# A change to a kernel

A Trainium2 kernel in raw Bass for eight cores. Each change is traced through the code before it is run; then its result is given, and at the end why.

## The inputs

From the reference program:

~~~python
D_MODEL = 1024
BATCH = 8
SEQ = 2048
DEPTH = 1
CHUNK = 64
D_RNN = D_MODEL // 2
RNN_BLOCKS = 8
RNN_BLOCK_W = D_RNN // RNN_BLOCKS
RNN_CONV_W = 4
RG_C = 8.0
ATT_HEAD_DIM = 64
D_ATT = D_MODEL // 2
N_ATT_HEADS = D_ATT // ATT_HEAD_DIM
LOOKBACK = 8
BAND = (LOOKBACK + 1) * CHUNK
REL_CLIP = 128
D_MIX = D_RNN + D_ATT
D_IN = 2 * D_RNN + 3 * D_ATT
D_FF = 2816
FFN_CONV_W = 3
EPS = 1e-6
ADA_SCALE = 0.5
NEG_INF = -1e30
def setup_inputs(seed: int = 0) -> dict:
    key = jax.random.key(seed)
    ks = jax.random.split(key, 24)
    f32 = jnp.float32
    nrm = lambda k, shape, s: jax.random.normal(k, shape, f32) * s
    u = jax.random.uniform(ks[12], (DEPTH, D_RNN), f32, 0.9, 0.999)
    return {
        "x": nrm(ks[0], (BATCH, SEQ, D_MODEL), 1.0),
        "c": nrm(ks[1], (BATCH, D_MODEL), 1.0),
        "ada_w": nrm(ks[2], (DEPTH, D_MODEL, 6 * D_MODEL), ADA_SCALE * D_MODEL ** -0.5),
        "ada_b": nrm(ks[3], (DEPTH, 6 * D_MODEL), 0.02),
        "norm1_g": 1.0 + nrm(ks[4], (DEPTH, D_MODEL), 0.02),
        "w_in": nrm(ks[5], (DEPTH, D_MODEL, D_IN), D_MODEL ** -0.5),
        "rnn_conv_w": nrm(ks[6], (DEPTH, RNN_CONV_W, D_RNN), RNN_CONV_W ** -0.5),
        "rnn_conv_b": nrm(ks[7], (DEPTH, D_RNN), 0.02),
        "rg_wa": nrm(ks[8], (DEPTH, RNN_BLOCKS, RNN_BLOCK_W, RNN_BLOCK_W), RNN_BLOCK_W ** -0.5),
        "rg_ba": nrm(ks[9], (DEPTH, D_RNN), 0.02),
        "rg_wx": nrm(ks[10], (DEPTH, RNN_BLOCKS, RNN_BLOCK_W, RNN_BLOCK_W), RNN_BLOCK_W ** -0.5),
        "rg_bx": nrm(ks[11], (DEPTH, D_RNN), 0.02),
        "rg_lambda": jnp.log(u) - jnp.log1p(-u),
        "rel_bias": nrm(ks[13], (DEPTH, N_ATT_HEADS, 2 * REL_CLIP + 1), 0.5),
        "w_out": nrm(ks[14], (DEPTH, D_MIX, D_MODEL), D_MIX ** -0.5),
        "norm2_g": 1.0 + nrm(ks[15], (DEPTH, D_MODEL), 0.02),
        "w_up": nrm(ks[16], (DEPTH, D_MODEL, 2 * D_FF), D_MODEL ** -0.5),
        "ffn_conv_w": nrm(ks[17], (DEPTH, FFN_CONV_W, 2 * D_FF), FFN_CONV_W ** -0.5),
        "ffn_conv_b": nrm(ks[18], (DEPTH, 2 * D_FF), 0.02),
        "w_down": nrm(ks[19], (DEPTH, D_FF, D_MODEL), D_FF ** -0.5),
        "final_g": 1.0 + nrm(ks[20], (D_MODEL,), 0.02),
    }
~~~

## The kernel

This version passes the check below. Parts that the changes do not touch are left out, as marked.

~~~python
import contextlib
import numpy as np
import concourse.bass as bass
import concourse.mybir as mybir
from concourse.bass_utils import run_bass_kernel_spmd
F32 = mybir.dt.float32
BF16 = mybir.dt.bfloat16
ALU = mybir.AluOpType
AF = mybir.ActivationFunctionType
S = 2048
D = 1024
NCORE = 8
# ... lines 13 to 24 stand in the diff
        IP_OUT[_T] = ("gl_out", _T - 15)
    else:
        _n = sum(1 for _k in range(_T + 1) if _k % 2 == _T % 2 and not 16 <= _k < 32)
        IP_OUT[_T] = ("ip_act" if _T % 2 == 0 else "ip_dve", _n)
TR = {0: (0, 1), 1: (0, 3), 2: (0, 5), 3: (0, 7), 4: (0, 7), 5: (2, 7), 6: (4, 7), 7: (6, 7)}
STEPS = []
for _c in range(4):
    for _qt in range(4):
        _js = [4] + [_j for _j in (0, 1, 2, 3, 5, 6, 7) if 4 * _qt - 4 + _j >= 0]
# ... lines 34 to 58 stand in the diff
        self.sems = sems
        self.passed = {}
    def wait_ge(self, name, count):
        if count > self.passed.get(name, 0):
            self.passed[name] = count
            self.h.wait_ge(self.sems[name], count)
def build_program():
    nc = bass.Bass("TRN2", target_bir_lowering=False)
    def din(name, shape):
        return nc.dram_tensor(name, list(shape), F32, kind="ExternalInput").ap()
    xT = din("xT", [D, S])
# ... lines 70 to 84 left out
    ident = din("ident", [128, 128])
    w_out = din("w_out", [D, D])
    w_up = din("w_up", [D, 2 * DFF])
    fcw = din("fcw", [128, 44 * 3])
# ... lines 89 to 98 stand in the diff
        nbytes = int(np.prod(shape[1:])) * (4 if dt == F32 else 2)
        if at is None:
            at = off[0]
            off[0] += (nbytes + 31) // 32 * 32
            assert off[0] <= SB_END, (name, off[0])
        return nc.alloc_sbuf_tensor_at(name, list(shape), dt, offset=at)
    prm = alloc("prm", [128, 576], F32)
    pc = [0]
    def pslot(n):
        pc[0] += n
        assert pc[0] <= 576
        return prm[:, pc[0] - n:pc[0]]
# ... lines 111 to 115 left out
    p_nfg = pslot(8)
    p_gm1 = pslot(8)
    p_gm2 = pslot(8)
    p_cw = pslot(16)
    p_cb = pslot(4)
    p_ba = pslot(4)
    p_bx = pslot(4)
    p_lam = pslot(4)
    p_cl = pslot(4)
    p_cl2 = pslot(4)
    p_tmp = pslot(8)
# ... lines 127 to 134 stand in the diff
    ones_bf = alloc("ones_bf", [128, 128], BF16)
    ident_bf = alloc("ident_bf", [128, 128], BF16)
    wabd = alloc("wabd", [128, 512], BF16)
    wxbd = alloc("wxbd", [128, 512], BF16)
    Etab = alloc("Etab", [128, 8, 640], BF16)
    STAGE0 = off[0]
    xfull = alloc("xfull", [128, 8, 2048], F32)
    xrp = alloc("xrp", [128, 4, 2056], BF16, at=STAGE0)
    gg = alloc("gg", [128, 4, 2048], BF16, at=STAGE0 + 16448)
# ... lines 144 to 151 stand in the diff
    t_acc = alloc("t_acc", [128, 1024], F32)
    t_xcb = alloc("t_xcb", [128, 1024], BF16)
    t_A = alloc("t_A", [128, 1024], F32)
    t_B = [alloc("t_B%d" % i, [128, 1024], F32) for i in range(2)]
    t_C = alloc("t_C", [128, 1024], F32)
    t_D = alloc("t_D", [128, 1024], F32)
    rstd = alloc("rstd", [128, 2048], F32, at=TMP0)
    sqb = [alloc("sqb%d" % i, [128, 2048], BF16, at=TMP0 + 8192 + 4096 * i) for i in range(2)]
    wring = [alloc("wring%d" % i, [128, 8, 512], BF16) for i in range(3)]
# ... lines 161 to 178 stand in the diff
    def bank(i, n=512, c0=0):
        return psum[:, i * 512 + c0:i * 512 + c0 + n]
    def cols(t):
        return slice(t * 512, (t + 1) * 512)
    def geom(k):
# ... lines 184 to 186 left out
        ob = 2 if (c * 4 + qt) % 2 == 0 else 6
        return c, qt, idx == 0, idx == nj - 1, 4 * qt - 4 + j, tlo * 64, (thi - tlo + 1) * 64, (tlo - 2 * j + 8) * 64, sb, ob
    def sp_program(h, sem):
        e = Lane(h, sem)
        h.dma_start(out=p_c, in_=cT[:, :]).then_inc(sem["c_in"], 16)
        for dst, src in ((p_adab, ada_bT), (p_n1g, n1g), (p_cw, cw), (p_cb, cb), (p_ba, rba), (p_bx, rbx), (p_lam, rlam),
                         (p_n2g, n2g), (p_nfg, nfg), (p_fcw, fcw), (p_fcb, fcb)):
# ... lines 194 to 225 stand in the diff
            if n >= 3:
                kind, i = PIECES[n - 3]
                if kind == "ada":
                    e.wait_ge("mod_mm", i + 1)
                else:
                    e.wait_ge("ip_mm", 16 * (i + 1))
# ... lines 232 to 305 stand in the diff
                for kc in range(8):
                    mm = h.matmul(bank(MODB, 1, i * 4 + jj), w[:, kc, jj * 128:(jj + 1) * 128], c_bf[:, kc:kc + 1], start=kc == 0, stop=kc == 7)
            mm.then_inc(sem["mod_mm"], 1)
        e.wait_ge("init", 1)
        for kc in range(8):
            e.wait_ge("n1_sq", kc + 1)
            for t in range(4):
                mm = h.matmul(bank(4 + t), ones_bf[:], sqb[kc % 2][:, cols(t)], start=kc == 0, stop=kc == 7)
            mm.then_inc(sem["n1_mm"], 1)
            if kc % 2 == 1:
                mod_piece(kc // 2)
        def ip_tile(T):
# ... lines 318 to 325 left out
            for kc in range(8):
                if p < 4:
                    mm = h.matmul(bank(T % 3), w[:, kc, mc * 128:(mc + 1) * 128], hy[:, kc, cols(t)], start=kc == 0, stop=kc == 7)
                else:
                    mm = h.matmul(bank(T % 3), hy[:, kc, T % 16 * 128:(T % 16 + 1) * 128], w[:, kc, :], start=kc == 0, stop=kc == 7)
            mm.then_inc(sem["ip_mm"], 1)
# ... lines 332 to 335 left out
        for u in range(32):
            q, j = u // 4, u // 8
            if u % 4 == 1:
                e.wait_ge("rg_dve", 8 * q + 3)
                if q >= 1:
                    e.wait_ge("rg_act", 6 * (q - 1) + 3)
                for t in range(2):
                    mm = h.matmul(bank(4 + t), wabd[:, j * 128:(j + 1) * 128], t_xcb[:, cols(t)], start=True, stop=True)
                mm.then_inc(sem["rg_mm"], 1)
                for t in range(2):
                    mm = h.matmul(bank(6 + t), wxbd[:, j * 128:(j + 1) * 128], t_xcb[:, cols(t)], start=True, stop=True)
# ... lines 347 to 354 stand in the diff
                for T in (77, 78, 79):
                    e.wait_ge(*IP_OUT[T])
                e.wait_ge("idn", 16)
                e.wait_ge("etb_dve", 16)
            elif k == 1:
                e.wait_ge("rg_act", 6 * 7 + 3)
            else:
                e.wait_ge("at_p", k - 1)
# ... lines 363 to 366 left out
            for x in range(2):
                mm = h.matmul(bank(sb + x, n), ident_bf[:], Etab[:, 2 * c + x, d0:d0 + n], start=False, stop=True)
            mm.then_inc(sem["at_s"], 1)
        def values(k):
            c, qt, first, last, kb, t0, n, d0, sb, ob = geom(k)
# ... lines 372 to 375 left out
            elif first and g >= 2:
                e.wait_ge("at_y", g - 1)
# ... lines 378 to 382 left out
            for x in range(2):
                pr = slice(x * 64, (x + 1) * 64)
                mm = h.matmul(psum[pr, (ob + 1) * 512 + t0:(ob + 1) * 512 + t0 + n], ones_bf[:, 0:64], p[:, x, 0:n], start=first, stop=last)
            mm.then_inc(sem["at_o"], 1)
        for k in range(NP + 1):
            if k < NP:
# ... lines 389 to 460 stand in the diff
        h.activation(p_tmp, p_c, AF.Tanh, scale=0.5).then_inc(sem["pre_act"], 1)
        e.wait_ge("prm", 16 * 11)
        h.activation(p_cl, p_lam, AF.Exp, scale=-1.0).then_inc(sem["pre_act"], 1)
        e.wait_ge("pre_act", 2)
        h.activation(p_cl, p_cl, AF.Ln, bias=1.0).then_inc(sem["pre_act"], 1)
        for kc in range(8):
# ... lines 467 to 469 left out
            h.activation(sqb[kc % 2][:], xfull[:, kc, :], AF.Square).then_inc(sem["n1_sq"], 1)
        e.wait_ge("n1_mm", 8)
        h.activation(rstd[:], psum[:, 2048:4096], AF.Ln, bias=EPS, scale=1.0 / D).then_inc(sem["n1_rstd"], 1)
        e.wait_ge("n1_rstd", 1)
        h.activation(rstd[:], rstd[:], AF.Exp, scale=-0.5).then_inc(sem["n1_rstd"], 1)
        for kc in range(8):
# ... lines 476 to 500 left out
        for u in range(32):
            q, j, ph = u // 4, u // 8, u % 4
            c0 = q % 2 * 1024
            if ph == 0:
# ... lines 505 to 509 left out
                h.activation(t_acc[:], xrp[:, j, 8 + c0:8 + c0 + 1024], AF.Identity, bias=p_cb[:, j:j + 1],
                             scale=p_cw[:, j * 4 + 3:j * 4 + 4]).then_inc(sem["rg_act"], 1)
            elif ph == 1:
# ... lines 513 to 517 left out
                h.activation(t_C[:], psum[:, 3072:4096], AF.Tanh, bias=p_bx[:, j:j + 1], scale=0.5).then_inc(sem["rg_act"], 1)
                e.wait_ge("rg_act", 6 * q + 2)
                h.activation(t_B[q % 2][:], t_A[:], AF.Exp, bias=p_cl2[:, j:j + 1], scale=p_cl2[:, j:j + 1]).then_inc(sem["rg_act"], 1)
                h.activation(t_A[:], t_A[:], AF.Exp, bias=p_cl[:, j:j + 1], scale=p_cl[:, j:j + 1]).then_inc(sem["rg_act"], 1)
            elif ph == 2:
                e.wait_ge("rg_act", 6 * q + 4)
                h.activation(t_B[q % 2][:], t_B[q % 2][:], AF.Sqrt, bias=1.0 / 16, scale=-1.0 / 16).then_inc(sem["rg_act"], 1)
            ip_tile(16 + 2 * u)
            ip_tile(17 + 2 * u)
        for k in range(NP):
            c, qt, first, last, kb, t0, n, d0, sb, ob = geom(k)
            e.wait_ge("at_s", k + 1)
# ... lines 530 to 621 stand in the diff
        h.scalar_tensor_tensor(p_tmp, p_tmp, 1.0, p_c, ALU.add, ALU.mult).then_inc(sem["pre_dve"], 1)
        e.wait_ge("pre_dve", 1)
        h.tensor_scalar(c_bf[:], p_tmp, 0.5, None, ALU.mult).then_inc(sem["pre_dve"], 1)
        e.wait_ge("prm", 16 * 11)
        e.wait_ge("pre_act", 3)
        h.tensor_scalar(p_cl2, p_cl, -8.0, None, ALU.mult).then_inc(sem["pre_dve"], 1)
        h.tensor_scalar(p_ba, p_ba, 0.5, None, ALU.mult).then_inc(sem["pre_dve"], 1)
        h.tensor_scalar(p_bx, p_bx, 0.5, None, ALU.mult).then_inc(sem["pre_dve"], 1)
        h.tensor_scalar(p_cl, p_cl, -4.0, None, ALU.mult).then_inc(sem["pre_dve"], 1)
        def mod_piece(i):
            e.wait_ge("mod_mm", i + 1)
            h.tensor_tensor(p_mod[:, i * 4:(i + 1) * 4], bank(MODB, 4, i * 4), p_adab[:, i * 4:(i + 1) * 4], ALU.add).then_inc(sem["mod_dve"], 1)
# ... lines 634 to 639 left out
        for kc in range(8):
# ... lines 641 to 666 left out
        for u in range(32):
            q, j, ph = u // 4, u // 8, u % 4
            c0 = q % 2 * 1024
# ... lines 670 to 674 left out
                h.scalar_tensor_tensor(t_acc[:], xrp[:, j, 5 + c0:5 + c0 + 1024], cwj[0], t_acc[:], ALU.mult, ALU.add).then_inc(sem["rg_dve"], 1)
                e.wait_ge("rg_dve", 8 * q + 1)
                h.scalar_tensor_tensor(t_acc[:], xrp[:, j, 6 + c0:6 + c0 + 1024], cwj[1], t_acc[:], ALU.mult, ALU.add).then_inc(sem["rg_dve"], 1)
                e.wait_ge("rg_dve", 8 * q + 2)
                e.wait_ge("rg_mm", 2 * q)
                h.scalar_tensor_tensor(t_xcb[:], xrp[:, j, 7 + c0:7 + c0 + 1024], cwj[2], t_acc[:], ALU.mult, ALU.add).then_inc(sem["rg_dve"], 1)
            elif ph == 2:
                e.wait_ge("rg_dve", 8 * q + 3)
                e.wait_ge("rg_act", 6 * q + 3)
                h.scalar_tensor_tensor(t_C[:], t_C[:], 1.0, t_xcb[:], ALU.add, ALU.mult).then_inc(sem["rg_dve"], 1)
                e.wait_ge("rg_act", 6 * q + 6)
                e.wait_ge("rg_dve", 8 * q + 4)
                h.tensor_tensor(t_C[:], t_C[:], t_B[q % 2][:], ALU.mult).then_inc(sem["rg_dve"], 1)
                e.wait_ge("rg_dve", 8 * q + 5)
                h.tensor_tensor_scan(t_D[:], t_A[:], t_C[:], p_carry[:, j:j + 1], ALU.mult, ALU.add).then_inc(sem["rg_dve"], 1)
                e.wait_ge("rg_dve", 8 * q + 6)
                h.tensor_copy(p_carry[:, j:j + 1], t_D[:, 1023:1024]).then_inc(sem["rg_dve"], 1)
            elif ph == 3:
                e.wait_ge("rg_dve", 8 * q + 7)
                e.wait_ge("gl_out", 4 * j + 4)
# ... lines 695 to 707 stand in the diff
                g = c * 4 + qt
                e.wait_ge("at_o", k + 1)
                e.wait_ge("at_y", g)
                h.reciprocal(rden[:], bank(ob + 1)).then_inc(sem["at_r"], 1)
                e.wait_ge("at_r", g + 1)
# ... lines 713 to 779 stand in the diff
        @block.tensor
        def _(h):
            pe_program(h, sem)
# ... lines 783 to 851 left out
~~~

## The check

Each version is built for the chip and then run in the instruction-level simulator with its race detector on. The run must end, and the outputs must be finite and agree with the reference within bounds. A version can fail by a data race, a semaphore race, a deadlock, NaN or inf, wrong values, a read of memory that it has not written, or a refusal by the build. The simulator fills memory that was never written with NaN and refuses most reads of bytes that still belong to an earlier tile.

## Change 1, to the kernel above

~~~diff
--- before.py
+++ after.py
@@ -13,12 +13,12 @@
 DFF = 2816
 NFC = DFF // 128
 EPS = 1e-6
-NU = 5
-ND = 2
+NU = 4
 B0 = 16512
 SB_END = 229344
-PIECES = [("ada", i) for i in range(4)] + [("win", i) for i in range(5)] + [("ada", i) for i in range(4, 12)] + [("wout", i) for i in range(2)]
+PIECES = [("ada", i) for i in range(4)] + [("win", i) for i in range(5)] + [("wout", i) for i in range(2)]
 PIECE_AT = {p: n for n, p in enumerate(PIECES)}
+MOD_AT = {4 + 3 * i: 4 + i for i in range(8)}
 IP_OUT = {}
 for _T in range(80):
     if 16 <= _T < 32:
@@ -34,25 +34,22 @@
         for _i, _j in enumerate(_js):
             STEPS.append((_c, _qt, _i, _j, len(_js)))
 NP = len(STEPS)
-N2 = [("ld", 0)]
-for _k in range(8):
-    N2.append(("add", _k))
-    if _k >= 1:
-        N2.append(("st", _k - 1))
-N2 += [("st", 7), ("ld", 8), ("rstd", 1)] + [("h2", _k) for _k in range(8)]
-FIN0 = [("sq", 0)]
-for _k in range(1, 8):
-    FIN0 += [("sq", _k), ("st", _k - 1)]
-FIN0 += [("st", 7), ("rstd", 2)] + [("out", _k) for _k in range(8)] + [("ld", _k) for _k in range(8)] + [("add", _k) for _k in range(8)]
+OBANK = (4, 5, 0, 1, 2, 6)
+OLAST = {OBANK[o % 6]: o for o in range(32)}
+LAG = 11
+DTILE = [(m, t) for m in range(8) for t in range(2)] + [(m, t) for t in (2, 3) for m in range(8)]
+FIN = {18: [(0, m) for m in range(4)], 19: [(0, m) for m in range(4, 8)], 20: [(1, m) for m in range(4)],
+       21: [(1, m) for m in range(4, 8)], 27: [(2, m) for m in range(4)], 28: [(2, m) for m in range(4, 8)]}
+def up_count(n, half):
+    return 1 + n + 2 * half if n < 2 else 2 * n + half + 1
 SEMS = (["c_in", "prm", "init", "wab", "wxb", "idn", "etb", "etb_dve"] + ["x%d" % i for i in range(8)] + ["w%d" % i for i in range(3)]
         + ["pre_act", "pre_dve", "n1_sq", "n1_mm", "n1_rstd", "n1_stt", "n1_h", "mod_mm", "mod_dve", "gm1", "gm2"]
         + ["ip_mm", "ip_act", "ip_dve", "gl_sq", "gl_in", "gl_th", "gl_out", "pad", "rg_mm", "rg_act", "rg_dve"]
-        + ["at_s", "at_p", "at_o", "at_r", "at_y", "op_mm", "op_act", "op_dve"]
-        + ["u%d" % i for i in range(NU)] + ["d%d_%d" % (i, k) for i in range(ND) for k in range(3)]
-        + ["xa%d" % i for i in range(8)] + ["xb%d" % i for i in range(8)] + ["nx0", "nx1"]
-        + ["x2_add", "sq_act", "st_mm", "rstd_ln", "rstd", "nt_stt", "h2_act", "n2_add"]
-        + ["up_mm", "up_act", "up_dve", "silu", "gb_mul", "dn_mm", "dn_dve", "fin_act", "fin_pool", "fin_dve", "x2b_add"]
-        + ["oa%d" % i for i in range(8)] + ["ob%d" % i for i in range(8)])
+        + ["at_s", "at_p", "at_o", "at_r", "at_y", "op_mm", "op_dve"]
+        + ["u%d" % i for i in range(NU)] + ["a0", "a1"] + ["wd%d" % m for m in range(8)]
+        + [p + "%d" % t for p in ("xr", "xs", "xd", "ov") for t in range(4)]
+        + ["sq_act", "st_mm", "rstd_ln", "rstd", "nt_stt", "h2_act"]
+        + ["up_mm", "up_act", "up_dve", "silu", "gb_mul", "dn_mm", "dn_dve", "fin_act", "fin_pool", "fin_dve"])
 class Lane:
     def __init__(self, h, sems):
         self.h = h
@@ -89,10 +86,13 @@
     fcb = din("fcb", [128, 44])
     w_down = din("w_down", [DFF, D])
     outT = nc.dram_tensor("outT", [D, S], F32, kind="ExternalOutput").ap()
+    x2d = nc.dram_tensor("x2d", [D, S], F32, kind="Internal").ap()
     ada_v = ada_w.rearrange("(kc p) n -> p kc n", p=128)
     win_v = w_in.rearrange("(kc p) n -> p kc n", p=128)
     wout_v = w_out.rearrange("(kc p) n -> p kc n", p=128)
     wup_v = w_up.rearrange("(kc p) n -> p kc n", p=128)
+    x_v = xT.rearrange("(kc p) n -> p kc n", p=128)
+    x2_v = x2d.rearrange("(kc p) n -> p kc n", p=128)
     wdn_v = w_down.rearrange("(kc p) n -> p kc n", p=128)
     off = [B0]
     def alloc(name, shape, dt, at=None):
@@ -127,8 +127,6 @@
     p_fcw = pslot(132)
     p_fcb = pslot(44)
     p_carry = pslot(4)
-    p_hz = pslot(8)
-    p_halo = pslot(176)
     sh1, sc1, g1m = p_mod[:, 0:8], p_mod[:, 8:16], p_mod[:, 16:24]
     sh2, sc2, g2m = p_mod[:, 24:32], p_mod[:, 32:40], p_mod[:, 40:48]
     c_bf = alloc("c_bf", [128, 8], BF16)
@@ -144,8 +142,6 @@
     qs = alloc("qs", [128, 4, 2048], BF16, at=STAGE0 + 16448 + 16384)
     ks = alloc("ks", [128, 4, 2048], BF16, at=STAGE0 + 16448 + 32768)
     off[0] = STAGE0 + 16448 + 49152
-    DL0 = STAGE0 + 16448 + 16384
-    delta1 = alloc("delta1", [128, 8, 2048], BF16, at=DL0)
     hy = alloc("hy", [128, 8, 2048], BF16)
     vt = alloc("vt", [128, 16, 512], BF16)
     TMP0 = off[0]
@@ -161,18 +157,26 @@
     pbuf = [alloc("pbuf%d" % i, [128, 2, 512], BF16) for i in range(4)]
     gt = [alloc("gt%d" % i, [128, 512], F32) for i in range(2)]
     rden = alloc("rden", [128, 512], F32)
-    off[0] = STAGE0
-    h2b = [alloc("h2h%d" % i, [128, 8, 1024], BF16) for i in range(2)]
-    assert off[0] <= DL0
-    off[0] = DL0 + 32768
-    gbuf = alloc("gbuf", [128, NFC, 1024], BF16)
-    x2h = alloc("x2h", [128, 8, 1024], F32)
-    cacc = [alloc("cacc%d" % i, [128, 1024], F32) for i in range(4)]
-    uring = [alloc("uring%d" % i, [128, 8, 128], BF16) for i in range(NU)]
-    dring = [alloc("dring%d" % i, [128, NFC, 128], BF16) for i in range(ND)]
-    rstd2 = alloc("rstd2", [128, 1024], F32)
-    sq2 = [alloc("sq2_%d" % i, [128, 1024], BF16) for i in range(2)]
-    ntmp = [alloc("ntmp%d" % i, [128, 1024], F32) for i in range(2)]
+    aring = [alloc("aring%d" % i, [128, 8, 512], BF16) for i in range(2)]
+    XRP, GG, QS, HY, VT = STAGE0, STAGE0 + 16448, STAGE0 + 32832, STAGE0 + 65600, STAGE0 + 98368
+    YATT, TMP, WR = HY + 16384, VT + 16384, VT + 43008
+    W0 = STAGE0 - 12288
+    CA = WR + 24576 + 5632
+    uring = [alloc("uring%d" % i, [128, 8, 128], BF16, at=W0 + 2048 * i) for i in range(NU)]
+    h2 = [alloc("h2_%d" % t, [128, 8, 512], BF16, at=QS + 8192 * t) for t in range(4)]
+    xb = [alloc("xb%d" % t, [128, 8, 512], F32, at=a) for t, a in enumerate((HY, XRP, VT, CA + 8192))]
+    sq2 = [alloc("sq2_%d" % i, [128, 512], BF16, at=TMP + 1024 * i) for i in range(4)]
+    rstd2 = [alloc("rstd2_%d" % i, [128, 512], F32, at=TMP + 4096 + 2048 * i) for i in range(2)]
+    ntmp = [alloc("ntmp%d" % i, [128, 512], F32, at=TMP + 8192 + 2048 * i) for i in range(4)]
+    cg = [[alloc("cg%d_%d" % (i, k), [128, 1024], F32, at=CA + 8192 * i + 4096 * k) for k in range(2)] for i in range(2)]
+    cv = [alloc("cv%d" % k, [128, 1024], F32, at=CA + 16384 + 4096 * k) for k in range(2)]
+    assert CA + 24576 <= SB_END
+    GA = ([XRP + 4096 * i for i in range(4)] + [GG + 4096 * i for i in range(4)] + [YATT + 4096 * i for i in range(4)]
+          + [WR + 4096 * i for i in range(6)] + [W0 + 8192, TMP + 22016, TMP + 8192, TMP + 12288])
+    gbuf = [alloc("gbuf%d" % f, [128, 2048], BF16, at=a) for f, a in enumerate(GA)]
+    wd = [alloc("wd%d" % m, [128, NFC, 128], BF16, at=a)
+          for m, a in enumerate([TMP + 16384, WR + 24576] + [QS + 5632 * i for i in range(5)] + [W0])]
+    x2b = [alloc("x2b%d" % t, [128, 8, 512], F32, at=a) for t, a in enumerate((HY, VT, CA, HY))]
     psum = nc.alloc_psum_tensor("psum", [128, 4096], F32)
     psv = psum.rearrange("p (b n) -> p b n", n=512)
     MODB = 3
@@ -194,32 +198,47 @@
             h.dma_start(out=dst, in_=src[:, :]).then_inc(sem["prm"], 16)
         for kc in range(8):
             h.dma_start(out=xfull[:, kc, :], in_=xT[kc * 128:(kc + 1) * 128, :]).then_inc(sem["x%d" % kc], 16)
-        e.wait_ge("op_mm", 32)
-        for kc in range(8):
-            h.dma_start(out=x2h[:, kc, :], in_=xT[kc * 128:(kc + 1) * 128, 0:1024]).then_inc(sem["xa%d" % kc], 16)
-        for n in range(16):
-            if n < 2:
-                e.wait_ge("h2_act", 8)
-            elif n < 10:
-                e.wait_ge("sq_act", 7 + n)
+        for t in range(4):
+            if t == 0:
+                e.wait_ge("ip_mm", 80)
+            elif t == 1:
+                e.wait_ge("rg_dve", 64)
+            elif t == 2:
+                e.wait_ge("at_o", NP)
             else:
-                e.wait_ge("h2_act", n - 1)
-            kc = n % 8
-            h.dma_start(out=ntmp[n % 2][:], in_=xT[kc * 128:(kc + 1) * 128, 1024:2048]).then_inc(sem["nx%d" % (n % 2)], 16)
-        for m in range(8):
-            e.wait_ge("fin_pool", m + 1)
-            h.dma_start(out=outT[m * 128:(m + 1) * 128, 0:1024], in_=x2h[:, m, :]).then_inc(sem["oa%d" % m], 16)
-        for kc in range(8):
-            e.wait_ge("oa%d" % kc, 16)
-            h.dma_start(out=x2h[:, kc, :], in_=xT[kc * 128:(kc + 1) * 128, 1024:2048]).then_inc(sem["xb%d" % kc], 16)
-        for m in range(8):
-            if m % 3 == 2:
-                e.wait_ge("fin_pool", 9 + m // 3)
-            else:
-                e.wait_ge("fin_dve", m + 1 - (m + 1) // 3)
-            h.dma_start(out=outT[m * 128:(m + 1) * 128, 1024:2048], in_=x2h[:, m, :]).then_inc(sem["ob%d" % m], 16)
-        for m in range(8):
-            e.wait_ge("ob%d" % m, 16)
+                e.wait_ge("at_y", 16)
+                e.wait_ge("mod_mm", 12)
+            for k in (0, 4):
+                h.dma_start(out=xb[t][:, k:k + 4, :], in_=x_v[:, k:k + 4, cols(t)]).then_inc(sem["xr%d" % t], 16)
+        for t in range(4):
+            for k in (0, 4):
+                e.wait_ge("op_dve", 8 * t + k + 4)
+                h.dma_start(out=x2_v[:, k:k + 4, cols(t)], in_=xb[t][:, k:k + 4, :]).then_inc(sem["xs%d" % t], 16)
+        def load_x2(t):
+            e.wait_ge("xs%d" % t, 32)
+            for k in (0, 4):
+                h.dma_start(out=x2b[t][:, k:k + 4, :], in_=x2_v[:, k:k + 4, cols(t)]).then_inc(sem["xd%d" % t], 16)
+        e.wait_ge("nt_stt", 8)
+        load_x2(0)
+        e.wait_ge("xs2", 32)
+        e.wait_ge("nt_stt", 24)
+        load_x2(1)
+        e.wait_ge("gb_mul", 2 * NFC)
+        load_x2(2)
+        for t in range(4):
+            if t == 2:
+                e.wait_ge("ov0", 128)
+                load_x2(3)
+            for m in range(8):
+                if t < 3:
+                    e.wait_ge("fin_dve", 8 * t + m + 1)
+                elif m in (2, 5):
+                    e.wait_ge("fin_pool", 1 + m // 3)
+                else:
+                    e.wait_ge("fin_dve", 24 + m + 1 - (m + 1) // 3)
+                h.dma_start(out=outT[m * 128:(m + 1) * 128, cols(t)], in_=x2b[t][:, m, :]).then_inc(sem["ov%d" % t], 16)
+        for t in range(4):
+            e.wait_ge("ov%d" % t, 128)
     def pool_program(h, sem):
         e = Lane(h, sem)
         def piece(n):
@@ -232,74 +251,75 @@
             kind, i = PIECES[n]
             src = {"ada": ada_v, "win": win_v, "wout": wout_v}[kind]
             h.dma_start(out=wring[n % 3][:], in_=src[:, :, i * 512:(i + 1) * 512]).then_inc(sem["w%d" % (n % 3)], 16)
+        def late_ada(i):
+            if i >= 6:
+                e.wait_ge("mod_mm", i - 1)
+            h.dma_start(out=aring[i % 2][:], in_=ada_v[:, :, i * 512:(i + 1) * 512]).then_inc(sem["a%d" % (i % 2)], 16)
         piece(0)
         piece(1)
         h.dma_start(out=wabd[:], in_=wa_bd[:, :]).then_inc(sem["wab"], 16)
         h.dma_start(out=wxbd[:], in_=wx_bd[:, :]).then_inc(sem["wxb"], 16)
-        for n in range(2, 8):
+        for n in range(2, 7):
             piece(n)
+        late_ada(4)
+        late_ada(5)
+        piece(7)
         h.dma_start(out=ident_bf[:], in_=ident[:, :]).then_inc(sem["idn"], 16)
         h.dma_start(out=Etab[:], in_=tbias.rearrange("h p n -> p h n")).then_inc(sem["etb"], 16)
-        for n in range(8, len(PIECES)):
-            piece(n)
+        late_ada(6)
+        late_ada(7)
+        piece(8)
+        late_ada(8)
+        late_ada(9)
+        piece(9)
+        late_ada(10)
+        late_ada(11)
+        piece(10)
         def load_u(n):
-            f, part = n % (2 * NFC) // 2, n % 2
-            c0 = part * DFF + f * 128
+            c0 = n % 2 * DFF + n // 2 * 128
             if n >= NU:
-                e.wait_ge("up_mm", n - NU + 1)
+                e.wait_ge("up_mm", up_count(n - NU, 1))
             h.dma_start(out=uring[n % NU][:], in_=wup_v[:, :, c0:c0 + 128]).then_inc(sem["u%d" % (n % NU)], 16)
-        def load_d(n):
-            m = n % 8
-            if n >= ND:
-                e.wait_ge("dn_mm", 2 * (n - ND + 1))
-            for k, (ka, kb) in enumerate(((0, 8), (8, 16), (16, 22))):
-                h.dma_start(out=dring[n % ND][:, ka:kb, :], in_=wdn_v[:, ka:kb, m * 128:(m + 1) * 128]).then_inc(sem["d%d_%d" % (n % ND, k)], 16)
-        def gate_product(g):
-            n1 = 2 * g + 1
-            f = g % NFC
-            e.wait_ge("silu", g + 1)
-            e.wait_ge("up_dve", 5 * n1 + 5)
-            if g >= NFC:
-                e.wait_ge("dn_mm", 16)
-            h.tensor_tensor(gbuf[:, f, :], cacc[f % 2][:], cacc[2 + f % 2][:], ALU.mult).then_inc(sem["gb_mul"], 1)
-        def unit(u):
-            kind, m = u
-            if kind == "out":
-                e.wait_ge("fin_act", m + 1)
-                e.wait_ge("rstd", 3)
-                h.tensor_tensor(x2h[:, m, :], x2h[:, m, :], rstd2[:], ALU.mult).then_inc(sem["fin_pool"], 1)
-            elif kind == "add":
-                e.wait_ge("xb%d" % m, 16)
-                h.tensor_tensor(x2h[:, m, :], x2h[:, m, :], delta1[:, m, 1024:2048], ALU.add).then_inc(sem["x2b_add"], 1)
-        e.wait_ge("op_mm", 32)
+        def load_d(m):
+            h.dma_start(out=wd[m][:], in_=wdn_v[:, :, m * 128:(m + 1) * 128]).then_inc(sem["wd%d" % m], 16)
+        def gate_product(f, k):
+            e.wait_ge("silu", 2 * f + k + 1)
+            e.wait_ge("up_dve", 4 * (2 * f + 1) + 2 * k + 2)
+            if f < 4:
+                e.wait_ge("xs1", 32)
+            elif f == 20:
+                e.wait_ge("h2_act", 32)
+            h.tensor_tensor(gbuf[f][:, k * 1024:(k + 1) * 1024], cg[f % 2][k][:], cv[k][:], ALU.mult).then_inc(sem["gb_mul"], 1)
+        e.wait_ge("rg_dve", 64)
+        load_d(0)
+        e.wait_ge("at_s", NP)
         for n in range(NU):
             load_u(n)
-        load_d(0)
-        for hf in range(2):
-            for f in range(NFC):
-                for part in range(2):
-                    n = (hf * NFC + f) * 2 + part
-                    if 1 <= n <= 4 * NFC - NU:
-                        load_u(n + NU - 1)
-                    if part == 0 and f > 0:
-                        gate_product(hf * NFC + f - 1)
-                if hf == 1:
-                    for u in FIN0[2 * f:2 * f + 2]:
-                        unit(u)
-            gate_product(hf * NFC + NFC - 1)
-            for m in range(8):
-                if hf * 8 + m + 1 < 16:
-                    load_d(hf * 8 + m + 1)
-        for m in (2, 5):
-            e.wait_ge("fin_act", 9 + m // 3)
-            e.wait_ge("rstd", 4)
-            h.tensor_tensor(x2h[:, m, :], x2h[:, m, :], rstd2[:], ALU.mult).then_inc(sem["fin_pool"], 1)
+        e.wait_ge("at_o", NP)
+        load_d(1)
+        for n in range(2 * NFC):
+            if n + NU < 2 * NFC:
+                load_u(n + NU)
+            if n % 2 == 1:
+                gate_product(n // 2, 0)
+                gate_product(n // 2, 1)
+            if n == 2 * NFC - 2:
+                e.wait_ge("up_mm", 4 * NFC)
+                for m in range(2, 8):
+                    load_d(m)
+        for i in range(2):
+            e.wait_ge("fin_act", i + 1)
+            e.wait_ge("rstd", 8)
+            h.tensor_tensor(x2b[3][:, 2 + 3 * i, :], x2b[3][:, 2 + 3 * i, :], rstd2[1][:], ALU.mult).then_inc(sem["fin_pool"], 1)
     def pe_program(h, sem):
         e = Lane(h, sem)
         def mod_piece(i):
-            n = PIECE_AT["ada", i]
-            w = wring[n % 3]
-            e.wait_ge("w%d" % (n % 3), 16 * (n // 3 + 1))
+            if i < 4:
+                w = wring[i % 3]
+                e.wait_ge("w%d" % (i % 3), 16 * (i // 3 + 1))
+            else:
+                w = aring[i % 2]
+                e.wait_ge("a%d" % (i % 2), 16 * (i // 2 - 1))
             e.wait_ge("pre_dve", 2)
             e.wait_ge("mod_dve", i)
             for jj in range(4):
@@ -347,8 +367,8 @@
                 mm.then_inc(sem["rg_mm"], 1)
             ip_tile(16 + 2 * u)
             ip_tile(17 + 2 * u)
-        for i in range(4, 12):
-            mod_piece(i)
+            if u in MOD_AT:
+                mod_piece(MOD_AT[u])
         def scores(k):
             c, qt, first, last, kb, t0, n, d0, sb, ob = geom(k)
             if k == 0:
@@ -389,72 +409,84 @@
                 scores(k)
             if k >= 1:
                 values(k - 1)
+        def stats(q):
+            if q < 32:
+                t, m, b = q // 8, q % 8, 3 if q // 8 % 2 == 0 else 7
+                if m == 0 and t >= 2:
+                    e.wait_ge("rstd_ln", t - 1)
+            else:
+                m, t = DTILE[q - 32]
+                b = 4 + t
+            e.wait_ge("sq_act", q + 1)
+            h.matmul(bank(b), ones_bf[:], sq2[q % 4][:], start=m == 0, stop=m == 7).then_inc(sem["st_mm"], 1)
         e.wait_ge("rg_dve", 64)
-        e.wait_ge("at_y", 16)
+        e.wait_ge("at_p", NP)
         for o in range(32):
-            m, t = o // 4, o % 4
+            t, m = o // 8, o % 8
             n = PIECE_AT["wout", m // 4]
             e.wait_ge("w%d" % (n % 3), 16 * (n // 3 + 1))
-            if o >= 3:
-                e.wait_ge("op_act" if (o - 3) % 2 == 0 else "op_dve", (o - 3) // 2 + 1)
+            e.wait_ge("at_y", 13 + t)
+            if OBANK[o % 6] == 2:
+                e.wait_ge("at_y", 15)
+            elif OBANK[o % 6] == 6:
+                e.wait_ge("at_y", 16)
+            if o >= 6:
+                e.wait_ge("op_dve", o - 5)
             for kc in range(8):
                 y = gg[:, kc, cols(t)] if kc < 4 else hy[:, kc, cols(t)]
-                mm = h.matmul(bank((80 + o) % 3), wring[n % 3][:, kc, m % 4 * 128:(m % 4 + 1) * 128], y, start=kc == 0, stop=kc == 7)
+                mm = h.matmul(bank(OBANK[o % 6]), wring[n % 3][:, kc, m % 4 * 128:(m % 4 + 1) * 128], y, start=kc == 0, stop=kc == 7)
             mm.then_inc(sem["op_mm"], 1)
-        def stats(q, b0):
-            e.wait_ge("sq_act", q + 1)
-            for t in range(2):
-                mm = h.matmul(bank(b0 + t), ones_bf[:], sq2[q % 2][:, cols(t)], start=q % 8 == 0, stop=q % 8 == 7)
-            mm.then_inc(sem["st_mm"], 1)
-        e.wait_ge("op_act", 16)
-        e.wait_ge("op_dve", 16)
-        for kc in range(8):
-            stats(kc, 6)
-        for hf in range(2):
-            e.wait_ge("h2_act", 8 * (hf + 1))
-            for f in range(NFC):
-                for part in range(2):
-                    n = (hf * NFC + f) * 2 + part
-                    b0 = n % 3 * 2
-                    e.wait_ge("u%d" % (n % NU), 16 * (n // NU + 1))
-                    if n >= 3:
-                        e.wait_ge("up_dve", 5 * (n - 3) + 3)
-                    if n == 44:
-                        e.wait_ge("rstd_ln", 2)
-                    for t in range(2):
-                        for kc in range(8):
-                            mm = h.matmul(bank(b0 + t), uring[n % NU][:, kc, :], h2b[hf][:, kc, cols(t)], start=kc == 0, stop=kc == 7)
-                    mm.then_inc(sem["up_mm"], 1)
-                if hf == 1:
-                    for kind, m in FIN0[2 * f:2 * f + 2]:
-                        if kind == "st":
-                            e.wait_ge("dn_dve", 16)
-                            stats(16 + m, 6)
-            e.wait_ge("gb_mul", NFC * (hf + 1))
-            if hf == 1:
-                e.wait_ge("rstd_ln", 3)
-                e.wait_ge("x2b_add", 8)
-            for m in range(8):
-                for t in range(2):
-                    g = hf * 16 + m * 2 + t
-                    s = (hf * 8 + m) % ND
-                    if g >= 2:
-                        e.wait_ge("dn_dve", g - 1)
-                    for k in range(3):
-                        e.wait_ge("d%d_%d" % (s, k), 16 * ((hf * 8 + m) // ND + 1))
-                    for kc in range(NFC):
-                        mm = h.matmul(bank(6 + t), dring[s][:, kc, :], gbuf[:, kc, cols(t)], start=kc == 0, stop=kc == NFC - 1)
-                    mm.then_inc(sem["dn_mm"], 1)
-                    if hf == 0:
-                        for kind, k in N2[2 * g:2 * g + 2]:
-                            if kind == "st":
-                                e.wait_ge("up_dve", 5 * 41 + 3)
-                                stats(8 + k, 4)
-                if hf == 1 and m >= 1:
-                    e.wait_ge("up_dve", 5 * 86 + 3)
-                    stats(24 + m - 1, 4)
-            if hf == 1:
-                stats(31, 4)
+            if o >= 2:
+                stats(o - 2)
+        def up_part(n, t):
+            b = n % 2 * 4 + t
+            if t == 0:
+                e.wait_ge("u%d" % (n % NU), 16 * (n // NU + 1))
+            if n < 2:
+                e.wait_ge("h2_act", 8 * (t + 1))
+                if b in OLAST:
+                    e.wait_ge("op_dve", OLAST[b] + 1)
+                else:
+                    e.wait_ge("rstd_ln", 3 if b == 3 else 4)
+            elif t == 0:
+                e.wait_ge("up_dve", 4 * (n - 2) + 2)
+            else:
+                e.wait_ge("up_dve", 4 * (n - 2) + 4)
+            for kc in range(8):
+                mm = h.matmul(bank(b), uring[n % NU][:, kc, :], h2[t][:, kc, :], start=kc == 0, stop=kc == 7)
+            if t % 2 == 1:
+                mm.then_inc(sem["up_mm"], 1)
+        stats(30)
+        up_part(0, 0)
+        stats(31)
+        for n, t in ((0, 1), (0, 2), (1, 0), (1, 1), (1, 2), (0, 3), (1, 3)):
+            up_part(n, t)
+        for n in range(2, 2 * NFC):
+            for t in range(4):
+                up_part(n, t)
+        def down_part(d, ka, kb):
+            m, t = DTILE[d]
+            e.wait_ge("wd%d" % m, 16)
+            if d >= 4:
+                e.wait_ge("dn_dve", d - 3)
+            for kc in range(ka, kb):
+                mm = h.matmul(bank(d % 4), wd[m][:, kc, :], gbuf[kc][:, cols(t)], start=kc == 0, stop=kc == NFC - 1)
+            if kb == NFC:
+                mm.then_inc(sem["dn_mm"], 1)
+        e.wait_ge("up_dve", 4 * (2 * NFC - 2) + 4)
+        e.wait_ge("gb_mul", 2 * NFC - 2)
+        for d in range(4):
+            down_part(d, 0, NFC - 1)
+        e.wait_ge("gb_mul", 2 * NFC)
+        for d in range(4):
+            down_part(d, NFC - 1, NFC)
+        e.wait_ge("up_dve", 8 * NFC)
+        for d in range(4, 32):
+            down_part(d, 0, NFC)
+            for q in range(0 if d == 4 else d - 2, d - 1):
+                stats(32 + q)
+        stats(62)
+        stats(63)
     def act_program(h, sem):
         e = Lane(h, sem)
         e.wait_ge("c_in", 16)
@@ -530,92 +562,77 @@
             if k >= 4:
                 e.wait_ge("at_o", k - 3)
             h.activation(pbuf[k % 4][:, :, 0:n], psv[:, sb:sb + 2, 0:n], AF.Exp).then_inc(sem["at_p"], 1)
-        for o in range(0, 32, 2):
-            m, t = o // 4, o % 4
-            e.wait_ge("op_mm", o + 1)
-            e.wait_ge("mod_dve", 6)
-            h.activation(delta1[:, m, cols(t)], bank((80 + o) % 3), AF.Copy, scale=g1m[:, m:m + 1]).then_inc(sem["op_act"], 1)
         def square(q, src):
-            if q >= 2:
-                e.wait_ge("st_mm", q - 1)
-            h.activation(sq2[q % 2][:], src, AF.Square).then_inc(sem["sq_act"], 1)
-        def make_rstd(r, b0):
-            e.wait_ge("st_mm", 8 * (r + 1))
-            h.activation(rstd2[:], psum[:, b0 * 512:b0 * 512 + 1024], AF.Ln, bias=EPS, scale=1.0 / D).then_inc(sem["rstd_ln"], 1)
+            if q >= 4:
+                e.wait_ge("st_mm", q - 3)
+            h.activation(sq2[q % 4][:], src, AF.Square).then_inc(sem["sq_act"], 1)
+        def make_rstd(r, b, sums):
+            e.wait_ge("st_mm", sums)
+            if 2 <= r < 6:
+                e.wait_ge("nt_stt", 8 * (r - 1))
+            elif r >= 6:
+                e.wait_ge("fin_dve", 8 * (r - 5))
+            h.activation(rstd2[r % 2][:], bank(b), AF.Ln, bias=EPS, scale=1.0 / D).then_inc(sem["rstd_ln"], 1)
             e.wait_ge("rstd_ln", r + 1)
-            h.activation(rstd2[:], rstd2[:], AF.Exp, scale=-0.5).then_inc(sem["rstd"], 1)
-        def h2_block(hf, kc):
-            e.wait_ge("nt_stt", 8 * hf + kc + 1)
-            h.activation(h2b[hf][:, kc, :], ntmp[kc % 2][:], AF.Identity, bias=sh2[:, kc:kc + 1]).then_inc(sem["h2_act"], 1)
-        for kc in range(8):
-            e.wait_ge("x2_add", kc + 1)
-            square(kc, x2h[:, kc, :])
-        make_rstd(0, 6)
+            h.activation(rstd2[r % 2][:], rstd2[r % 2][:], AF.Exp, scale=-0.5).then_inc(sem["rstd"], 1)
+        def h2_item(i):
+            t, kc = i // 8, i % 8
+            e.wait_ge("nt_stt", i + 1)
+            h.activation(h2[t][:, kc, :], ntmp[i % 4][:], AF.Identity, bias=sh2[:, kc:kc + 1]).then_inc(sem["h2_act"], 1)
         e.wait_ge("mod_dve", 12)
-        for kc in range(8):
-            h2_block(0, kc)
-        def silu(g):
-            f = g % NFC
-            e.wait_ge("up_dve", 10 * g + 5)
-            h.activation(cacc[f % 2][:], cacc[f % 2][:], AF.Silu).then_inc(sem["silu"], 1)
-        def fin_unit(u):
-            kind, m = u
-            if kind == "sq":
-                e.wait_ge("dn_dve", 2 * (m + 1))
-                square(16 + m, x2h[:, m, :])
-            elif kind == "rstd":
-                make_rstd(2, 6)
-            elif kind == "out":
-                h.activation(x2h[:, m, :], x2h[:, m, :], AF.Copy, scale=p_nfg[:, m:m + 1]).then_inc(sem["fin_act"], 1)
-        def n2_unit(u):
-            kind, k = u
-            if kind == "add":
-                e.wait_ge("n2_add", k + 1)
-                square(8 + k, ntmp[k % 2][:])
-            elif kind == "rstd":
-                e.wait_ge("nt_stt", 8)
-                make_rstd(1, 4)
-            elif kind == "h2":
-                h2_block(1, k)
-        for hf in range(2):
-            for f in range(NFC):
-                g = hf * NFC + f
-                for part in range(2):
-                    n = 2 * g + part
-                    ci = part * NFC + f
-                    pu = n % 3 * 1024
-                    hz = p_hz[:, n % 2 * 4:n % 2 * 4 + 4]
-                    hw = hf * 88 + 2 * ci
-                    ca = cacc[part * 2 + f % 2]
-                    e.wait_ge("up_mm", n + 1)
-                    if n >= 2:
-                        e.wait_ge("up_dve", 5 * (n - 2) + 5)
-                    h.activation(hz[:, 2:4], psum[:, pu:pu + 2], AF.Copy).then_inc(sem["up_act"], 1)
-                    h.activation(p_halo[:, hw:hw + 2], psum[:, pu + 1022:pu + 1024], AF.Copy).then_inc(sem["up_act"], 1)
-                    if g >= 2:
-                        e.wait_ge("gb_mul", g - 1)
-                    h.activation(ca[:], psum[:, pu:pu + 1024], AF.Identity, bias=p_fcb[:, ci:ci + 1],
-                                 scale=p_fcw[:, ci * 3 + 2:ci * 3 + 3]).then_inc(sem["up_act"], 1)
-                    if part == 1:
-                        silu(g)
-                if hf == 1:
-                    for u in FIN0[2 * f:2 * f + 2]:
-                        fin_unit(u)
-            for g in range(16):
-                if hf == 0:
-                    for u in N2[2 * g:2 * g + 2]:
-                        n2_unit(u)
-                elif g % 2 == 1:
-                    e.wait_ge("dn_dve", 16 + g + 1)
-                    square(24 + g // 2, x2h[:, g // 2, :])
-        e.wait_ge("fin_pool", 8)
-        make_rstd(3, 4)
+        for o in range(32 + LAG):
+            if o < 32:
+                e.wait_ge("op_dve", o + 1)
+                square(o, xb[o // 8][:, o % 8, :])
+            if o in (10, 18, 26, 34):
+                t = (o - 10) // 8
+                make_rstd(t, 3 if t % 2 == 0 else 7, 8 * t + 8)
+            if o >= LAG:
+                h2_item(o - LAG)
+        def taps(n, k):
+            ci = n % 2 * NFC + n // 2
+            f = n // 2
+            pu = n % 2 * 2048 + k * 1024
+            e.wait_ge("up_mm", up_count(n, k))
+            if n % 2 == 0:
+                ca = cg[f % 2][k]
+                if f >= 2:
+                    e.wait_ge("gb_mul", 2 * (f - 2) + k + 1)
+            else:
+                ca = cv[k]
+                if f >= 1:
+                    e.wait_ge("gb_mul", 2 * (f - 1) + k + 1)
+                else:
+                    e.wait_ge("xs3", 32)
+            if n == 2 and k == 0:
+                e.wait_ge("xs3", 32)
+            h.activation(ca[:], psum[:, pu:pu + 1024], AF.Identity, bias=p_fcb[:, ci:ci + 1],
+                         scale=p_fcw[:, ci * 3 + 2:ci * 3 + 3]).then_inc(sem["up_act"], 1)
+        def silu(f, k):
+            e.wait_ge("up_dve", 8 * f + 2 * k + 2)
+            h.activation(cg[f % 2][k][:], cg[f % 2][k][:], AF.Silu).then_inc(sem["silu"], 1)
+        for f in range(NFC):
+            taps(2 * f, 0)
+            taps(2 * f, 1)
+            taps(2 * f + 1, 0)
+            silu(f, 0)
+            silu(f, 1)
+            taps(2 * f + 1, 1)
+        for d in range(32):
+            m, t = DTILE[d]
+            e.wait_ge("dn_dve", d + 1)
+            square(32 + d, x2b[t][:, m, :])
+            if d == 17:
+                make_rstd(4, 4, 47)
+                make_rstd(5, 5, 48)
+            elif d == 26:
+                make_rstd(6, 6, 56)
         for m in (2, 5):
-            h.activation(x2h[:, m, :], x2h[:, m, :], AF.Copy, scale=p_nfg[:, m:m + 1]).then_inc(sem["fin_act"], 1)
+            h.activation(x2b[3][:, m, :], x2b[3][:, m, :], AF.Copy, scale=p_nfg[:, m:m + 1]).then_inc(sem["fin_act"], 1)
+        make_rstd(7, 7, 64)
     def dve_program(h, sem):
         e = Lane(h, sem)
         h.memset(p_carry, 0.0)
-        h.memset(p_halo, 0.0)
         h.memset(ones_bf[:], 1.0).then_inc(sem["init"], 1)
         e.wait_ge("c_in", 16)
         e.wait_ge("pre_act", 1)
@@ -695,13 +712,13 @@
                 h.tensor_tensor(gg[:, j, c0:c0 + 1024], gg[:, j, c0:c0 + 1024], t_D[:], ALU.mult).then_inc(sem["rg_dve"], 1)
             ip_tile(16 + 2 * u)
             ip_tile(17 + 2 * u)
+            if u in MOD_AT:
+                mod_piece(MOD_AT[u])
             if u == 7:
                 e.wait_ge("etb", 16)
                 for hh in range(8):
                     h.memset(Etab[0:64, hh, 576:640], -30000.0).then_inc(sem["etb_dve"], 1)
                     h.memset(Etab[64:128, hh, 0:64], -30000.0).then_inc(sem["etb_dve"], 1)
-        for i in range(4, 12):
-            mod_piece(i)
         for k in range(NP):
             c, qt, first, last, kb, t0, n, d0, sb, ob = geom(k)
             if last:
@@ -713,67 +730,49 @@
                 h.tensor_tensor(hy[:, 4 + c, cols(qt)], bank(ob), rden[:], ALU.mult).then_inc(sem["at_y"], 1)
         e.wait_ge("mod_dve", 12)
         h.scalar_tensor_tensor(p_gm2, sc2, 1.0, p_n2g, ALU.add, ALU.mult).then_inc(sem["gm2"], 1)
-        for o in range(1, 32, 2):
-            m, t = o // 4, o % 4
-            e.wait_ge("op_mm", o + 1)
-            h.tensor_scalar(delta1[:, m, cols(t)], bank((80 + o) % 3), g1m[:, m:m + 1], None, ALU.mult).then_inc(sem["op_dve"], 1)
-        e.wait_ge("op_act", 16)
-        e.wait_ge("op_dve", 16)
         e.wait_ge("gm2", 1)
-        for kc in range(8):
-            e.wait_ge("xa%d" % kc, 16)
-            h.tensor_tensor(x2h[:, kc, :], x2h[:, kc, :], delta1[:, kc, 0:1024], ALU.add).then_inc(sem["x2_add"], 1)
-        e.wait_ge("x2_add", 8)
-        e.wait_ge("rstd", 1)
-        for kc in range(8):
-            e.wait_ge("h2_act", kc - 1)
-            h.scalar_tensor_tensor(ntmp[kc % 2][:], x2h[:, kc, :], p_gm2[:, kc:kc + 1], rstd2[:], ALU.mult, ALU.mult).then_inc(sem["nt_stt"], 1)
-        def n2_unit(u):
-            kind, k = u
-            if kind == "add":
-                e.wait_ge("nx%d" % (k % 2), 16 * (k // 2 + 1))
-                h.tensor_tensor(ntmp[k % 2][:], ntmp[k % 2][:], delta1[:, k, 1024:2048], ALU.add).then_inc(sem["n2_add"], 1)
-            elif kind == "h2":
-                e.wait_ge("rstd", 2)
-                e.wait_ge("nx%d" % (k % 2), 16 * ((8 + k) // 2 + 1))
-                h.tensor_tensor(ntmp[k % 2][:], ntmp[k % 2][:], delta1[:, k, 1024:2048], ALU.add).then_inc(sem["n2_add"], 1)
-                e.wait_ge("n2_add", 8 + k + 1)
-                h.scalar_tensor_tensor(ntmp[k % 2][:], ntmp[k % 2][:], p_gm2[:, k:k + 1], rstd2[:], ALU.mult, ALU.mult).then_inc(sem["nt_stt"], 1)
-        for hf in range(2):
-            for f in range(NFC):
-                g = hf * NFC + f
-                for part in range(2):
-                    n = 2 * g + part
-                    ci = part * NFC + f
-                    pu = n % 3 * 1024
-                    hz = p_hz[:, n % 2 * 4:n % 2 * 4 + 4]
-                    hr = (1 - hf) * 88 + 2 * ci
-                    ca = cacc[part * 2 + f % 2]
-                    w0, w1 = p_fcw[:, ci * 3:ci * 3 + 1], p_fcw[:, ci * 3 + 1:ci * 3 + 2]
-                    if hf == 1:
-                        e.wait_ge("up_act", 3 * (n - 2 * NFC) + 2)
-                    h.tensor_copy(hz[:, 0:2], p_halo[:, hr:hr + 2]).then_inc(sem["up_dve"], 1)
-                    e.wait_ge("up_act", 3 * n + 3)
-                    h.scalar_tensor_tensor(ca[:, 2:1024], psum[:, pu + 1:pu + 1023], w1, ca[:, 2:1024], ALU.mult, ALU.add).then_inc(sem["up_dve"], 1)
-                    e.wait_ge("up_dve", 5 * n + 2)
-                    h.scalar_tensor_tensor(ca[:, 2:1024], psum[:, pu:pu + 1022], w0, ca[:, 2:1024], ALU.mult, ALU.add).then_inc(sem["up_dve"], 1)
-                    h.scalar_tensor_tensor(ca[:, 0:2], hz[:, 1:3], w1, ca[:, 0:2], ALU.mult, ALU.add).then_inc(sem["up_dve"], 1)
-                    e.wait_ge("up_dve", 5 * n + 4)
-                    h.scalar_tensor_tensor(ca[:, 0:2], hz[:, 0:2], w0, ca[:, 0:2], ALU.mult, ALU.add).then_inc(sem["up_dve"], 1)
-            for g in range(16):
-                m, t = g // 2, g % 2
-                if hf == 1 and g == 0:
-                    e.wait_ge("x2b_add", 8)
-                e.wait_ge("dn_mm", hf * 16 + g + 1)
-                h.scalar_tensor_tensor(x2h[:, m, cols(t)], bank(6 + t), g2m[:, m:m + 1], x2h[:, m, cols(t)], ALU.mult, ALU.add).then_inc(sem["dn_dve"], 1)
-                if hf == 0:
-                    for u in N2[2 * g:2 * g + 2]:
-                        n2_unit(u)
+        for o in range(32 + LAG):
+            if o < 32:
+                t, m = o // 8, o % 8
+                e.wait_ge("xr%d" % t, 32)
+                e.wait_ge("op_mm", o + 1)
+                h.scalar_tensor_tensor(xb[t][:, m, :], bank(OBANK[o % 6]), g1m[:, m:m + 1], xb[t][:, m, :], ALU.mult, ALU.add).then_inc(sem["op_dve"], 1)
+            if o >= LAG:
+                i = o - LAG
+                t, kc = i // 8, i % 8
+                e.wait_ge("rstd", t + 1)
+                if i >= 4:
+                    e.wait_ge("h2_act", i - 3)
+                e.wait_ge("op_dve", i + 1)
+                h.scalar_tensor_tensor(ntmp[i % 4][:], xb[t][:, kc, :], p_gm2[:, kc:kc + 1], rstd2[t % 2][:], ALU.mult, ALU.mult).then_inc(sem["nt_stt"], 1)
+        def final_norm(t, m):
+            e.wait_ge("rstd", 5 + t)
+            h.scalar_tensor_tensor(x2b[t][:, m, :], x2b[t][:, m, :], p_nfg[:, m:m + 1], rstd2[t % 2][:], ALU.mult, ALU.mult).then_inc(sem["fin_dve"], 1)
+        def taps(n, k):
+            ci = n % 2 * NFC + n // 2
+            w0, w1 = p_fcw[:, ci * 3:ci * 3 + 1], p_fcw[:, ci * 3 + 1:ci * 3 + 2]
+            ca = cg[n // 2 % 2][k] if n % 2 == 0 else cv[k]
+            pu = n % 2 * 2048 + k * 1024
+            z1, z0 = (1, 2) if k == 0 else (0, 0)
+            e.wait_ge("up_act", 2 * n + k + 1)
+            h.scalar_tensor_tensor(ca[:, z1:1024], psum[:, pu + z1 - 1:pu + 1023], w1, ca[:, z1:1024], ALU.mult, ALU.add).then_inc(sem["up_dve"], 1)
+            e.wait_ge("up_dve", 4 * n + 2 * k + 1)
+            h.scalar_tensor_tensor(ca[:, z0:1024], psum[:, pu + z0 - 2:pu + 1022], w0, ca[:, z0:1024], ALU.mult, ALU.add).then_inc(sem["up_dve"], 1)
+        for n in range(2 * NFC):
+            taps(n, 0)
+            taps(n, 1)
+        for d in range(32):
+            m, t = DTILE[d]
+            if t == 0 or t == 3:
+                e.wait_ge("nt_stt", 8)
+            e.wait_ge("xd%d" % t, 32)
+            e.wait_ge("dn_mm", d + 1)
+            h.scalar_tensor_tensor(x2b[t][:, m, :], bank(d % 4), g2m[:, m:m + 1], x2b[t][:, m, :], ALU.mult, ALU.add).then_inc(sem["dn_dve"], 1)
+            for tt, mm in FIN.get(d, []):
+                final_norm(tt, mm)
         e.wait_ge("dn_dve", 32)
-        e.wait_ge("rstd", 4)
-        for m in range(8):
-            if m % 3 != 2:
-                h.scalar_tensor_tensor(x2h[:, m, :], x2h[:, m, :], p_nfg[:, m:m + 1], rstd2[:], ALU.mult, ALU.mult).then_inc(sem["fin_dve"], 1)
+        for m in (0, 1, 3, 4, 6, 7):
+            final_norm(3, m)
     with contextlib.ExitStack() as es:
         sem = {n: es.enter_context(nc.semaphore("s_" + n)) for n in SEMS}
         block = es.enter_context(nc.Block())
~~~

### Trace

1. Hunks in order.
   - `PIECES` drops ada 4 to 11. `MOD_AT`, `OBANK`, `OLAST`, `LAG`, `DTILE`, `FIN` and `up_count` are new, and `SEMS` is replaced.
   - DRAM `x2d` is added; `p_hz`, `p_halo` and `delta1` go.
   - SBUF aliases: `aring`, `uring`, `h2`, `xb`, `sq2`, `rstd2`, `ntmp`, `cg`, `cv`, `gbuf`, `wd`, `x2b`.
   - SP: `xr` loads, `xs` stores, `xd` reloads, `ov` outputs.
   - Pool: `late_ada`, `load_u`, `load_d`, `gate_product`.
   - PE: mod pieces inside the u loop; `stats`, `up_part`, `down_part`.
   - ACT: `square`, `make_rstd`, `h2_item`, `taps`, `silu`. DVE: op, norm, taps, down, `final_norm`.

2. Space. STAGE0 = 16512 + 2304 + 32 + 256 + 256 + 1024 + 1024 + 10240 = 31648. VT = 130016, TMP = 146400, WR = 173024. After `wring` (24576), `pbuf` 8192, `gt` 4096, `rden` 2048 and `aring` 16384, the end is 228320, below 229344. CA + 24576 = 227808. W0 = 19360 is the start of `wabd`. Both asserts hold.

3. Weight ring. wout is n = 9 and 10, in slots 0 and 1, each the fourth load, so the wait is 64 and loads 0,3,6,9 and 1,4,7,10 supply it. In `aring`, i=4 waits 16, i=6 waits 32, i=10 waits 64. `late_ada(6)` waits `mod_mm` 5, so piece 4 has been read.

4. Can Pool stall behind those waits? `late_ada(7)` needs `mod_mm` 6 (u=7), before `piece(8)`, whose tiles T>=64 come at u=24. `late_ada(9)` needs piece 7 at u=13. `piece(7)` waits `ip_mm` 16, ahead of Etab, which DVE needs at u=7. PE and DVE call `mod_piece` at the same u, and PE waits only for earlier `mod_dve`. No cycle. Bank 3 is outside `T % 3` and 4 to 7.

5. xb loads over old data. `xb[0]` covers hy 0..3, waiting `ip_mm` 80; attention writes hy 4..7. `xb[1]` on xrp waits `rg_dve` 64. `xb[2]` on vt waits `at_o` NP. `xb[3]` spans WR+38400 to WR+54784, the tail of `rden` plus `aring`; `at_y` 16 and `mod_mm` 12 cover both.

6. Output projection banks. o=0 and 1 take banks 4 and 5, then 0 and 1, after `at_p` NP. The sb assignment is left out, but `at_p` NP covers every score read. Bank 2 waits `at_y` 15 and bank 6 `at_y` 16. Reuse waits `op_dve` o-5, the reader of o-6.

7. Does `stats(0)`, issued after o=2, hit bank 3 while DVE still reads a denominator there? PE has waited only `at_y` 14. It also waits `sq_act` 1, behind `op_dve` 1, which DVE issues after `e.wait_ge("at_r", g + 1)` for g=14 and 15. Those waits are on the reciprocals reading banks 3 and 7, so both banks are free.

8. Norm pipeline. rstd 0 is made at ACT o=10 with `st_mm` 8; PE reaches `stats(7)` at o=9. DVE item 0 is at o=11. For t=2, o=26 needs `st_mm` 24 and `nt_stt` 8; t=3, at 34, needs `stats(31)`, which sits behind `up_part(0, 0)`. That needs `h2_act` 8 (ACT iteration 18) and `op_dve` 27. It closes without a cycle. `ntmp` reuse waits `h2_act` i-3, and bank 3 reuse for t=2 waits `rstd_ln` 1.

9. `up_count`. PE order is (0,0),(0,1),(0,2),(1,0),(1,1),(1,2),(0,3),(1,3), so increments are n0 half 0, n1 half 0, n0 half 1, n1 half 1: 1, 2, 3, 4. The function gives 1, 2, 3, 4; n=2 gives 5 and 6, n=43 gives 87 and 88. Banks 3 and 7 wait `rstd_ln` 3 and 4; the others use `OLAST`, for example bank 4 with o=30 and count 31.

10. Convolution halo. For k=1 DVE reads `pu - 1` and `pu - 2`, the end of the previous bank. May PE overwrite bank t=1 first? Only t=0 starts at `4 * (n - 2) + 2`; t>=1 waits `4 * (n - 2) + 4`, after both k=1 taps. For k=0, z1=1 and z0=2 leave causal zeros; ACT wrote all of `ca`. Operand lengths match: 1024, 1023 and 1022.

11. cg, cv and gate. `cv[k]` is rewritten after `gb_mul` 2(f-1)+k+1, `cg` after 2(f-2)+k+1. `gate_product` waits `silu` 2f+k+1 and `up_dve` 4(2f+1)+2k+2. The first writes over `xb[3]` wait `xs3` 32, and ACT has already met `nt_stt` 32 through `h2_item(31)`, so DVE reads are over too.

12. gbuf. f=0..3 overwrite `xb[1]`: `xs1` 32 covers the store, and the up result for (1,1) needed `h2_act` 16, hence `nt_stt` 16. GG, YATT and WR were read by out-projection matmuls preceding up in PE order. f=20 and 21 lie exactly on `ntmp`, guarded by `h2_act` 32. f=19 starts at TMP+22016, where `wd[0]` ends.

13. Pool at n=42 waits `up_mm` 88 before gate 21. PE n=43 needs taps of 41, which need `gb_mul` 40 from gate 19, issued at n=39. No deadlock. `wd[2..6]` overwrite h2 and `wd[7]` uring only after all up matmuls. `wd[1]` ends at CA and waits `at_o` NP.

14. The single `load_d` DMA has 22 short runs per partition, 2816 in all. Is there an overflow? The Trainium skill's hang page warns of too many descriptors for the 16 KiB-per-partition Pool carveout. Its DMA page puts descriptors at 16 B and each ring on 16 partitions; 2816 × 16 B is 45056 B against 262144 B even for one whole group. The exact limit is not stated; the size leaves room.

15. Down. `down_part` 0..3 with kc<21 wait gates 0..20 and `up_dve` 172, freeing banks 0..3; kc=21 waits `gb_mul` 44. Stats in banks 4..7 start after `up_dve` 176. st_mm 47 is q=46, the last t=0 tile; 48 is t=1; 56 is q=55, the last t=2 tile.

16. Reload cycle? d=24 needs `xd3`, which needs `ov0` 128, thus `fin_dve` 8 from FIN 18 and 19, thus rstd 5 made by ACT after d=17. PE delivers `stats(46)` after d=16. SP issues `load_x2(3)` before waiting for t=2 outputs. At d=27 rstd 7 needs `stats(55)`, after PE d=25 and `dn_dve` 22. No cycle.

17. x2b overlays. `x2b[0]` waits `nt_stt` 8 and `xs0`; `x2b[1]` waits `xs2`, `nt_stt` 24 and `xs1`; `x2b[2]` on cg waits `gb_mul` 44. `rstd2` reuse by r=6 and 7 waits `fin_dve` 8 and 16. SP counts for t=3 run 25 to 30, matching six DVE tiles, and `fin_pool` 1 and 2 serve m=2 and 5. The `xr`, `xs`, `xd` and `ov` semaphores are waited only at full totals (32, 128).

18. Engine legality: Pool `tensor_tensor` touches SBUF only; casting loads stay on Pool; SP copies are fp32. DVE instructions take one PSUM input each.

19. No fault is found. The riskiest new access is `stats(0)` on bank 3 ahead of the `at_y` 15 wait, closed by `e.wait_ge("sq_act", q + 1)` through DVE's `at_r` wait. Residual risk lies in left-out lines and the dense aliasing. The forecast is a pass.

Verdict before the run: it passes the check (chance of passing: 83 in 100).

### Result

The version passed the check. It also gave the right result on a Trainium2 chip.

## Why change 1 passed

A near version deadlocked:

~~~text
DeadlockException: Deadlock detected!
simulate(): machine quiescent with 5 timeline(s) still parked — deadlock:
  Core 0: PE waits for ACT, ACT waits for PE.
  Core 0: PE is stuck at I-2805 (EventSemaphore, just before kernel.py:456): s_h2_act (Sem183) is 31 and must be >= 32. ACT I-5903 (Activation, kernel.py:581) would add 1, but comes 5 instructions after I-5898, where ACT is stuck.
  Core 0: ACT is stuck at I-5898 (EventSemaphore, just before kernel.py:575): s_st_mm (Sem179) is 32 and must be >= 40. PE I-4413 (Matmult, kernel.py:421) would add 1, but comes 1608 instructions after I-2805, where PE is stuck; 31 more instructions would add to it.
[cut]
~~~

From that version to this one:

~~~diff
--- before.py
+++ after.py
@@ -585,5 +585,5 @@
                 e.wait_ge("op_dve", o + 1)
                 square(o, xb[o // 8][:, o % 8, :])
-            if o >= 10 and (o - 10) % 8 == 0:
+            if o in (10, 18, 26, 34):
                 t = (o - 10) // 8
                 make_rstd(t, 3 if t % 2 == 0 else 7, 8 * t + 8)
~~~

The ACT loop runs `for o in range(32 + LAG)`, so o goes from 0 to 42. Sums exist for four tiles only, and `if o in (10, 18, 26, 34):` makes exactly four `make_rstd` calls, wanting `st_mm` 8, 16, 24 and 32. PE supplies the 32 with `stats(0)` to `stats(31)`, the last just after `up_part(0, 0)`.

The near version's test `(o - 10) % 8 == 0` is also true at o = 42, a trip that exists only because LAG is 11. There t = 4, and `make_rstd(4, 3, 40)` waits for `st_mm` 40. In the same trip `h2_item(31)`, the activation that brings `h2_act` to 32, stands after that wait.

PE reaches `up_part(0, 3)`, which needs `h2_act` 32, and the next `stats` calls come only after all the up work and the first five down tiles. The message shows exactly this: `s_h2_act` 31 of 32 on PE, `s_st_mm` 32 of 40 on ACT, and the next `st_mm` increment 1608 instructions after PE's stuck wait. With the tuple, o = 35 to 42 only run `h2_item`, and `h2_act` reaches 32.

The deciding rule comes from the code and the message: each engine meets its waits in program order.

The trace in hindsight. The forecast was right. Recounted: STAGE0 31648, the ends 228320 and 227808, `up_count` 1 to 4, the `st_mm` marks 47, 48 and 56, and the SP counts 25 to 30 all hold.

Step 8 decides the case: it checks the `make_rstd` trips at 10, 26 and 34 against `stats`, but does not say that the drain trips 35 to 42 add no fifth call, the spot where the near version broke. Step 19 ranks `stats(0)` on bank 3 as riskiest instead.

Step 6 rested on the left-out score banks, and step 14 on a ring limit not stated. The passed run, in the simulator and on the chip, settles both for these inputs.

To carry over. When a software-pipelined loop is lengthened by a lag to drain its last items, evaluate every periodic condition in it on the drain trips too, and check that each count it waits for is produced before the partner engine waits for work that stands behind that wait.
